# A change to a kernel

A Trainium2 kernel in raw Bass. Each change is traced through the code before it is run; then its result is given, and at the end why.

## The inputs

From the reference program:

~~~python
D_MODEL = 1024
BATCH = 1
SEQ = 256
DEPTH = 2
N_MIXERS = 2
GRID_W = 64
Q_BLOCK = 128
EPS = 1e-6
A_HEAD_DIM = 64
A_N_HEADS = D_MODEL // (2 * A_HEAD_DIM)
A_ROT = A_HEAD_DIM // 4
ROPE_THETA_1D = 500000.0
B_HEAD_DIM = 128
B_N_HEADS = D_MODEL // B_HEAD_DIM
B_N_KV = max(1, B_N_HEADS // 4)
B_GROUP = B_N_HEADS // B_N_KV
ROPE_THETA_AXIAL = 10000.0
D_FF = -(-8 * D_MODEL // (3 * 256)) * 256
N_A_LAYERS = (DEPTH + 1) // 2
N_B_LAYERS = DEPTH // 2
DEPTH_2 = 1
GMLP_WIDTH = 768
GMLP_GROUPS = 4
GMLP_GROUP_DIM = GMLP_WIDTH // GMLP_GROUPS
GMLP_CHUNK = 128
HEAD_DIM = 64
HEADS_PER_GROUP = 4
DILATED_GROUPS = ((128, 1), (512, 4), (2048, 16))
N_ATTN_GROUPS = 3
N_ATTN_HEADS = N_ATTN_GROUPS * HEADS_PER_GROUP
ATTN_WIDTH = N_ATTN_HEADS * HEAD_DIM
ATTN_OUT_WIDTH = HEADS_PER_GROUP * HEAD_DIM
ATTN_BLOCK = 128
ROPE_THETA = 500000.0
ROT_DIM = HEAD_DIM // 4
N_BRANCHES = 2
IN_WIDTH = 2 * GMLP_WIDTH + 3 * ATTN_WIDTH + N_BRANCHES * D_MODEL
D_FF_2 = 2816
def setup_inputs(seed=0):
    out = dict(first_inputs(seed))
    for name, value in second_inputs(seed + 1).items():
        if name != "x":
            out[name + "_2"] = value
    return out
def setup_inputs(seed=0):
    import zlib
    import numpy as np
    out = dict(_drawn_inputs(seed))
    spreads = {}
    factors = {'ada_b': 2.785,
     'norm1_g': 8.0,
     'norm2_g': 5.829,
     'a_lam_q1': 3.585,
     'a_lam_k1': 8.0,
     'a_lam_q2': 8.0,
     'a_subln_g': 8.0,
     'b_qnorm_g': 8.0,
     'b_knorm_g': 8.0,
     'mix_norm_g_2': 4.736,
     'gmlp_norm_g_2': 8.0,
     'ffn_norm_g_2': 10.926,
     'conv_b_2': 31.464,
     'final_norm_g_2': 8.064}
    for name, (base, spread) in spreads.items():
        noise = np.random.default_rng([zlib.crc32(name.encode()), seed]).standard_normal(out[name].shape)
        drawn = base * np.exp(spread * noise) if base else spread * noise
        out[name] = __import__('jax').numpy.asarray(drawn.astype(out[name].dtype))
    for name, factor in factors.items():
        out[name] = (out[name] * factor).astype(out[name].dtype)
    return out
~~~

## The kernel

This version passes the check below. Parts that the changes do not touch are left out, as marked.

~~~python
import math
from contextlib import ExitStack
import numpy as np
import concourse.bass as bass
from concourse import mybir
F32 = mybir.dt.float32
F32R = mybir.dt.float32r
I32 = mybir.dt.int32
ALU = mybir.AluOpType
ACT = mybir.ActivationFunctionType
AX = mybir.AxisListType
P = 128
D = 1024
S = 256
T = S // P
KD = D // P
FF = 2816
KF = FF // P
CH = 512
HC = CH // 2
# ... lines 21 to 28 left out
QKV_A, WO_A, IN_0, OUT_0, QKV_B, WO_B, IN_1, OUT_1 = 0, 24, 32, 76, 98, 110, 118, 162
IN_C, TAIL_C, BR_A, BR_B, OUT_C, UP_C, DOWN_C, END = 184, 228, 230, 236, 238, 246, 290, 312
RAW = 4
SPL = 6
LOOP = 8
TILES_A = [(c, u) for u0 in (0, 2) for c in range(3) for u in (u0, u0 + 1)] + [(c, u) for c in range(3, 6) for u in range(4)]
BANKS_A = (0, 1, 2, 1, 0, 1)
CHUNK_DONE_A = {7: 0, 9: 1, 11: 2, 15: 3, 19: 4, 23: 5}
BANKS_FREE_A = {12: 2, 20: 4}
ADA_SLOTS = 4
EARLY = 10
# ... lines 40 to 50 stand in the diff
LOAD_BEFORE = {**FOLD_AFTER, 30: 25, 31: 26, 32: 28, 33: 29, 34: 30, 35: 30, 36: 31, 37: 32, 38: 32, 39: 33}
DIRECT = (30, 31)
# ... lines 53 to 58 stand in the diff
SHARED_WITH = {4: 0, 6: 4, 7: 6, 9: 7, 10: 3}
QK_STEPS_A = {13: 0, 14: 1, 15: 2, 16: 3, 18: 4, 19: 5, 20: 6, 21: 7}
LEAD, LEAD_EV, AHEAD = 3, 2, 2
SCORE_BANKS_A = (0, 4, 0, 2, 0, 2, 0, 2)
PAIR_BANKS_A = (6, 6, 4, 6)
PV_BANKS_A = (5, 7, 5, 7, 5, 7, 5, 7)
# ... lines 65 to 71 stand in the diff
def pieces_done(o, t, p):
    first = sum(4 if n == 3 else 2 * len(pieces(n)) for n in range(o))
    if o == 3:
# ... lines 75 to 78 left out
HALF = D // 2
# ... lines 80 to 89 left out
def at(const, turn=None, per=0):
    return const if turn is None else const + turn * per
def cols(start, turn, per, size):
    first = start if turn is None else start + turn * per
    return slice(first, first + size)
def program(nc, x_in, c_in, ada_w, ada_b, norm1_g, norm2_g, a_w_qkv, a_w_o, lq1, lk1, lq2, lk2,
# ... lines 96 to 99 left out
    with ctx:
        def sem(name):
            return ctx.enter_context(nc.semaphore(name))
        def sb(name, shape, dt=F32):
            return ctx.enter_context(nc.sbuf_tensor(name, shape, dt))
        raw = sb("raw", [P, RAW, 2, CH])
        ada = sb("ada", [P, ADA_SLOTS, 2, CH])
        w_hi = sb("w_hi", [P, SPL, 2, CH], F32R)
        w_lo = sb("w_lo", [P, SPL, 2, CH], F32R)
        h_hi = sb("h_hi", [P, KD, S], F32R)
        h_lo = sb("h_lo", [P, KD, S], F32R)
        x = sb("x", [P, T, D])
        ident = sb("ident", [P, P])
        ones = sb("ones", [P, P])
# ... lines 114 to 119 left out
        ada_acc = sb("ada_acc", [P, 2, CH])
        gate_row = sb("gate_row", [P, D])
# ... lines 122 to 132 left out
        def at_p(name, shape, first, dt=F32):
            return nc.alloc_sbuf_tensor_at(name, shape, dt, offset=p_base + 4 * first)
# ... lines 135 to 141 left out
        att = at_u("att", [P, T, D], 8192)
# ... lines 143 to 152 left out
        y_c = at_u("y_c", [P, T, D], 7680)
        gmlp_row = at_u("gmlp_row", [P, 768], 9728)
        early = at_u("early", [P, EARLY, 2, CH], 0)
        ada_u = at_u("ada_u", [P, D], 10240)
        rope_tc = at_u("rope_tc", [P, T, 24, 16], 10496)
        proj = at_p("proj", [P, T, W2_COLS], 0)
        xn = at_p("xn", [P, T, D], 0)
        square_d = at_p("square_d", [P, 4, P], 2048)
        square_a = at_p("square_a", [P, T, 10, P], 2560)
        hf = at_p("hf", [P, KD, S], 2048)
        hf_mod = at_p("hf_mod", [P, KD // 2, S], 4096)
        xs = at_p("xs", [P, T, D], 2048)
        res = at_p("res", [P, 2 * T, CH], 4096)
        act_s = at_p("act_s", [P, 2, T, HC], 6144)
        act_u = at_p("act_u", [P, 2, T, HC], 7168)
        av = at_p("av", [P, 2, T, CH], 6144)
        conv_t = at_p("conv_t", [P, 2, 2, S], 8192)
        row = at_p("row", [P, D], 9216)
        ada_late = at_p("ada_late", [P, D], 8192)
        ada_row = at_p("ada_row", [P, D], 9216)
        same_lane = at_p("same_lane", [P, 4, 32], 10240)
        block_sums = at_p("block_sums", [P, 32], 10368)
        stage_v = at_p("stage_v", [P, 3, P], 10752)
        lam_v = at_p("lam_v", [P, 4, 64], 11136)
        w_sp = at_p("w_sp", [P, 4, P], 9216)
        freq_row = at_p("freq_row", [P, 8], 11392)
        pos_i = at_p("pos_i", [P, T], 11400, I32)
        pos_f = at_p("pos_f", [P, T], 11408)
        ang = at_p("ang", [P, T, 8], 11416)
# ... lines 182 to 187 stand in the diff
        product = proj[:, :, 1536 + D:3072]
        merged_b = at_p("merged_b", [P, 2 * T, CH], W2_COLS)
        bank = [ctx.enter_context(nc.psum_tensor(f"bank{n}", [P, CH], F32)) for n in range(8)]
# ... lines 191 to 197 left out
        hi_done = sem("hi_done")
        lo_done = sem("lo_done")
        mm_done = sem("mm_done")
        ada_done = sem("ada_done")
# ... lines 202 to 224 left out
        hf_ok = sem("hf_ok")
        h_hi_ok, h_lo_ok = sem("h_hi_ok"), sem("h_lo_ok")
        res_ok = sem("res_ok")
# ... lines 228 to 233 stand in the diff
        u_t = sem("u_t")
        u_hi_ok, u_lo_ok = sem("u_hi_ok"), sem("u_lo_ok")
        av_ok, av_t, conv_ok, gelu_ok, cu_ok, c_hi, c_lo = (
# ... lines 237 to 274 left out
        def _(sp):
            def slot_free(m, turn=None):
# ... lines 277 to 280 left out
                if m >= RAW:
                    sp.wait_ge(lo_done, m - RAW + 1)
            def load_wide(m, w, u, c0, turn=None, n=CH, per=2 * CH):
# ... lines 284 to 296 left out
            def load_ada(a):
# ... lines 298 to 300 left out
                if a in (14, 15):
                    sp.wait_ge(ada_done, a - 14 + 3)
                if a - ADA_SLOTS in DIRECT:
                    sp.wait_ge(direct_done, DIRECT.index(a - ADA_SLOTS) + 1)
                elif a >= 18:
                    sp.wait_ge(ada_done, folded(a - ADA_SLOTS + 1))
# ... lines 307 to 386 left out
            for t in range(T):
                sp.wait_ge(out_d, t + 1)
                sp.dma_start(out[0, t * P:(t + 1) * P, HALF:D], xn[:, t, HALF:D]).then_inc(stored, 16)
            sp.wait_ge(stored, 32 * T)
        def acc_of(g):
            if g in (1, 8):
                return gate_row[:] if g == 1 else ada_late[:]
            if g in (2, 5):
                return ada_u[:]
            return ada_row[:] if g in (3, 10) else ada_acc[:].rearrange("p a n -> p (a n)")
# ... lines 397 to 399 left out
        def _(pool):
            power = [0]
            nc.gpsimd.memset(ident[:], 0.0).then_inc(const_ok, 1)
            nc.gpsimd.memset(ones[:], 1.0).then_inc(const_ok, 1)
# ... lines 404 to 407 left out
            def bias_row(g):
# ... lines 409 to 412 left out
                nc.gpsimd.memset(acc_of(g), 0.0).then_inc(bias_zero, 1)
                pool.wait_ge(bias_zero, n + 1)
                pool.dma_start(acc_of(g)[0:1], ada_b[layer:layer + 1, j * D:(j + 1) * D]).then_inc(bias_in, 16)
# ... lines 416 to 424 left out
            def norm(v):
                for t in range(T):
                    pool.wait_ge((sq0, sq1)[t], v + 1)
                    inv_sqrt(t, 1, D).then_inc(rstd_ok, 1)
            def root(r, with_y=False):
# ... lines 430 to 433 left out
                for t in range(T):
                    mean, after, mean_y, after_y, first, second = (stat[:, c:c + 1] for c in (
# ... lines 436 to 449 left out
            pool.wait_ge(ada_done, 8)
# ... lines 451 to 460 left out
            pool.wait_ge(ada_done, 12)
# ... lines 462 to 475 left out
            pool.wait_ge(gate_mm, 2)
# ... lines 477 to 479 left out
            pool.wait_ge(mm_done, OUT_0 + 14)
# ... lines 481 to 503 left out
            pool.wait_ge(mm_done, IN_1 + 4)
# ... lines 505 to 508 left out
            pool.wait_ge(mm_done, IN_C)
# ... lines 510 to 514 left out
            pool.wait_ge(mm_done, UP_C + 4)
# ... lines 516 to 519 left out
        def _(act):
            def split(m, turn=None):
                if m >= END:
                    return
                m = at(m, turn, LOOP)
                act.wait_ge(raw_in[m % RAW], 32 * (m // RAW + 1))
                if m >= SPL:
                    act.wait_ge(mm_done, m - SPL + 1)
                nc.scalar.activation(w_hi[:, m % SPL], raw[:, m % RAW], ACT.Copy).then_inc(hi_done, 1)
# ... lines 529 to 531 left out
            def scale(t):
                act.wait_ge(rstd_ok, t + 1)
                nc.scalar.activation(xn[:, t], x[:, t], ACT.Copy, scale=stat[:, RSTD + t:RSTD + t + 1]).then_inc((xn0, xn1)[t], 1)
            def operand(v, column=None):
                for kk in range(4):
                    if v in AFFINE:
                        act.wait_ge(hf_ok, 4 * OLD[v] + kk + 1)
                        nc.scalar.activation(h_hi[:, 2 * kk:2 * kk + 2], hf[:, 2 * kk:2 * kk + 2], ACT.Copy).then_inc(h_hi_ok, 1)
                    else:
                        act.wait_ge(t_done, 4 * TURNED[v] + kk + 1)
                        nc.scalar.activation(h_hi[:, 2 * kk:2 * kk + 2], bank[4 + kk][:].rearrange("p (k s) -> p k s", k=2),
                                             ACT.Copy, scale=1.0 if column is None else column).then_inc(h_hi_ok, 1)
            def part_square(r, t, n):
                act.wait_ge(part_x, 4 * r + (2 * n + t if r == 3 else 2 * t + n) + 1)
                span = slice(n * HALF, (n + 1) * HALF)
# ... lines 547 to 550 left out
                else:
                    nc.scalar.activation(xs[:, t, span], x[:, t, span], ACT.Square, scale=1 / 32, accum_out=mean).then_inc(part_sx, 1)
# ... lines 553 to 559 left out
            def part_operand(o, t, p, gain=None, shift=None):
# ... lines 561 to 563 left out
                if gain is None:
                    nc.scalar.activation(h_hi[:, k0:k1, tok], bank[4 + 2 * p + t][:].rearrange("p (k s) -> p k s", s=P),
                                         ACT.Copy).then_inc(half_hi, 1)
# ... lines 567 to 616 left out
            def gate_half(n, h):
                act.wait_ge(gate_mm, 2 * n + h + 1)
                nc.scalar.activation(gate_row[:, h * CH:(h + 1) * CH], bank[GATE_BANKS_B[h] if n == 2 else 7][:],
                                     ACT.Copy).then_inc(gate_ok, 1)
# ... lines 621 to 639 left out
            for kk in range(4):
                act.wait_ge(t_done, kk + 1)
                nc.scalar.activation(hf[:, 2 * kk:2 * kk + 2], bank[4 + kk][:].rearrange("p (k s) -> p k s", k=2),
                                     ACT.Copy).then_inc(raw_x, 1)
            def high_0(kk):
                act.wait_ge(raw_x, kk + 1)
                act.wait_ge(gain_ok, kk // 2 + 1)
                for k in (2 * kk, 2 * kk + 1):
                    last = nc.scalar.activation(h_hi[:, k], hf[:, k], ACT.Identity, scale=gains[:, k:k + 1],
                                                bias=mod[:, k:k + 1])
                last.then_inc(h_hi_ok, 1)
            act.wait_ge(setup_t, 2)
            nc.scalar.activation(vecs[:], bank[1][:, 0:237], ACT.Copy).then_inc(setup, 1)
            split(0)
            high_0(0)
            high_0(1)
            for m in range(1, SPL + AHEAD):
                split(m)
# ... lines 658 to 668 left out
            def take_chunk_a(c):
                act.wait_ge(mm_done, [m for m, n in CHUNK_DONE_A.items() if n == c][0] + 1)
                for t in range(T):
                    last = nc.scalar.activation(proj[:, t, c * CH:(c + 1) * CH], bank[2 * BANKS_A[c] + t][:], ACT.Copy)
                last.then_inc(evac, 1)
            for m in range(24):
                if m + LEAD in QK_STEPS_A:
                    n = QK_STEPS_A[m + LEAD]
                    act.wait_ge(qk_t, n + 1)
                    nc.scalar.activation(qkT[:, 2 * n:2 * n + 2], bank[4 + n % 4][:].rearrange("p (k s) -> p k s", k=2),
                                         ACT.Copy).then_inc(qk_a, 1)
# ... lines 680 to 685 left out
                if AHEAD <= m < 22:
                    split(QKV_A + SPL + m)
                if m == 8:
                    act.wait_ge(setup_t, 3)
                    nc.scalar.activation(w_spT[:], bank[7][:].rearrange("p (g t) -> p g t", g=4), ACT.Copy).then_inc(setup, 1)
# ... lines 691 to 693 left out
            def high_a(p):
                act.wait_ge(t_done, 4 * TURNED[1] + p + 1)
                nc.scalar.activation(h_hi[:, 2 * p:2 * p + 2], bank[PAIR_BANKS_A[p]][:].rearrange("p (k s) -> p k s", k=2),
                                     ACT.Copy, scale=stat[:, MISC + 6:MISC + 7]).then_inc(h_hi_ok, 1)
            NH = 8
            for i in range(NH + 3):
                if 2 <= i < NH + 2:
                    h = i - 2
                    act.wait_ge(wgt_t, h + 1)
                    nc.scalar.activation(wgtT[:, h % 2], bank[4][:].rearrange("p (k s) -> p k s", k=2),
# ... lines 704 to 714 stand in the diff
                    for t in range(T):
                        last = nc.scalar.activation(att[:, t, h * P:(h + 1) * P], bank[PV_BANKS_A[h]][:, t * P:(t + 1) * P],
                                                    ACT.Square, scale=stat[:, RDEN + 4 * h + t:RDEN + 4 * h + t + 1],
                                                    accum_out=stat[:, SS + 2 * h + t:SS + 2 * h + t + 1])
                    last.then_inc(o_sq, 1)
            for m in range(WO_A, IN_0 - SKEW):
                split(m + SPL)
                if m < WO_A + 2:
                    high_a(2 + m - WO_A)
# ... lines 724 to 729 stand in the diff
                    last = nc.scalar.activation(act_s[:, b, t], bank[2 * b + t][:, 0:HC], ACT.Silu)
                last.then_inc(s_act, 1)
            def u_high(f, c, b, turn=None):
                act.wait_ge(u_t, at(NCH_FF * f + c + 1, turn, 2))
                nc.scalar.activation(u_hi[:, cols(2 * c, turn, 4, 2), :], bank[4 + b][:].rearrange("p (k s) -> p k s", k=2),
                                     ACT.Copy).then_inc(u_hi_ok, 1)
            def feed_forward(base, f, gate_n):
                for j in range(4):
                    split(base + SPL + j)
                silu(base, f, 0, 0)
                for turn in range(5):
                    for j in range(LOOP):
# ... lines 742 to 747 stand in the diff
                            gate_half(gate_n, (8 * turn + j - 18) // 4)
                for k in range(KF - SKEW):
                    if k == 3:
                        u_high(f, NCH_FF - 1, 0)
                    split(base + 4 * NCH_FF + SPL + k)
# ... lines 753 to 755 left out
                    if f == 1 and k in (15, 17):
                        gate_half(gate_n, (k - 15) // 2)
            feed_forward(IN_0, 0, 1)
            boundary(1, 1, QKV_B, gains, mod[:, 48:56])
            act.wait_ge(part_x, 4 * 1 + 4)
            gate(2)
            def take_chunk_b(n):
                act.wait_ge(mm_done, QKV_B + 4 * n + 4)
                c = CHUNKS_B[n]
                for t in range(T):
                    last = nc.scalar.activation(proj[:, t, c * CH:(c + 1) * CH], bank[n % 2 * 2 + t][:], ACT.Copy)
# ... lines 767 to 774 left out
            def take_queries(p):
                act.wait_ge(qk_t, 8 + 1 + p + 1)
                nc.scalar.activation(qkT[:, 2 * p:2 * p + 2], bank[4 + (2 * p + 1 if p == 0 else 2 * p) % 3][:].rearrange(
                    "p (k s) -> p k s", k=2), ACT.Copy).then_inc(qk_a, 1)
# ... lines 779 to 788 left out
            def take_probs(i):
# ... lines 790 to 792 left out
                nc.scalar.activation(probT_b[:, i % 2], bank[4 + i % 3][:].rearrange("p (k s) -> p k s", k=2),
                                     ACT.Copy).then_inc(wgt_ev, 1)
            def high_b(p):
# ... lines 796 to 802 stand in the diff
                split(QKV_B + SPL + m)
                if m == 5:
# ... lines 805 to 812 stand in the diff
            take_chunk_b(2)
            take_probs(0)
            take_probs(1)
# ... lines 816 to 821 left out
            split(QKV_B + SPL + 9)
# ... lines 823 to 825 left out
            split(QKV_B + SPL + 10)
# ... lines 827 to 831 left out
            split(QKV_B + SPL + 11)
            split(WO_B + SPL)
            take_probs(6)
            take_probs(7)
            split(WO_B + 1 + SPL)
            high_b(3)
            split(WO_B + 2 + SPL)
            split(WO_B + 3 + SPL)
# ... lines 840 to 842 left out
            def take_columns(c, b):
                act.wait_ge(mm_done, IN_C + 4 * (c + 1))
                for t in range(T):
                    last = nc.scalar.activation(proj[:, t, c * CH:(c + 1) * CH], bank[2 * b + t][:], ACT.Copy,
                                                scale=stat[:, ROOT_Y + t:ROOT_Y + t + 1])
                last.then_inc(evac, 1)
            for m in range(16):
                split(IN_C + SPL + m)
# ... lines 851 to 883 left out
            def y_high(j):
                act.wait_ge(y_t, j + 1)
                to = y_hi[:, 2 * j:2 * j + 2] if j < 3 else h_hi[:, 6:8]
                nc.scalar.activation(to, bank[(6, 7, 5, 4)[j]][:].rearrange("p (k s) -> p k s", k=2),
                                     ACT.Copy).then_inc(y_hi_ok, 1)
            for m in range(16, 46):
                if m in QK_STEPS:
                    f = 2 * (m - QK_STEPS[0]) + 1
                    act.wait_ge(c_qkt, f + 1)
                    nc.scalar.activation(qkT[:, 2 * f:2 * f + 2], bank[4 + f % 4][:].rearrange("p (k s) -> p k s", k=2),
                                         ACT.Copy).then_inc(c_qka, 1)
# ... lines 895 to 901 left out
                if m in (35, 39, 43):
                    act.wait_ge(mm_done, IN_C + m + 1)
# ... lines 904 to 915 left out
            act.wait_ge(mm_done, TAIL_C + 2)
# ... lines 917 to 936 left out
            def take_first():
                act.wait_ge(mm_done, UP_C + 4)
# ... lines 939 to 944 left out
            def c_high(c, b, turn=None):
                act.wait_ge(cu_ok, at(c + 1, turn, 2))
                nc.scalar.activation(u_hi[:, cols(2 * c, turn, 4, 2), :], conv_t[:, b], ACT.Copy).then_inc(c_hi, 1)
# ... lines 948 to 979 left out
        def _(v_):
# ... lines 981 to 986 left out
            def low(m, turn=None):
                if m >= END:
                    return
                m = at(m, turn, LOOP)
                v_.wait_ge(hi_done, m + 1)
                ve.tensor_tensor(w_lo[:, m % SPL], raw[:, m % RAW], w_hi[:, m % SPL].bitcast(F32),
                                 ALU.subtract).then_inc(lo_done, 1)
                if m in TAKE_AFTER:
                    take_vector(TAKE_AFTER[m])
                for a, q in FOLD_AFTER.items():
                    if q == m:
                        fold(a)
            def fold(a):
# ... lines 1000 to 1003 left out
                if k == 0:
                    if g in SHARED_WITH:
                        v_.wait_ge(ada_red, COLUMN[SHARED_WITH[g]] + 1)
                    if g:
                        v_.wait_ge(ada_done, folded(a))
                    if g in GATES:
                        v_.wait_ge(bias_in, 16 * (GATES.index(g) + 1))
                        ve.scalar_tensor_tensor(out=acc, in0=w, scalar=cond[:, 0:1], in1=acc, op0=ALU.mult,
                                                op1=ALU.add).then_inc(ada_done, 1)
                    else:
                        ve.tensor_scalar(acc, w, cond[:, 0:1], None, ALU.mult).then_inc(ada_done, 1)
                else:
                    v_.wait_ge(ada_done, folded(a))
                    last = ve.scalar_tensor_tensor(out=acc, in0=w, scalar=cond[:, k:k + 1], in1=acc, op0=ALU.mult, op1=ALU.add)
                    if k < 7 or g not in BY_BLOCKS:
                        last.then_inc(ada_done, 1)
                    else:
# ... lines 1021 to 1023 left out
                        ve.tensor_reduce(block_sums[:], w.rearrange("p (b r) -> p b r", r=32), AX.X, ALU.add).then_inc(ada_done, 1)
# ... lines 1025 to 1040 left out
            def operand(v, gain=None, shift=None, column=None, then=None):
# ... lines 1042 to 1047 left out
                for kk in range(4):
# ... lines 1049 to 1054 left out
                    v_.wait_ge(h_hi_ok, 4 * OLD[v] + kk + 1)
# ... lines 1056 to 1064 left out
                    last.then_inc(h_lo_ok, 1)
                    if then is not None:
                        then(kk)
            def part_residual(r, s, done, t, n, gated=None, banks=(0, 1, 2, 3)):
# ... lines 1069 to 1071 left out
                else:
                    v_.wait_ge(mm_done, done)
                span = slice(n * HALF, (n + 1) * HALF)
# ... lines 1075 to 1080 left out
                ve.tensor_tensor(x[:, t, span], more, x[:, t, span], ALU.add).then_inc(part_x, 1)
# ... lines 1082 to 1111 left out
            def part_operand(o, t, p, gain=None, shift=None):
                k0, k1 = pieces(o)[p]
                n = pieces_done(o, t, p)
                tok = slice(t * P, (t + 1) * P)
                hi, lo = h_hi[:, k0:k1, tok], h_lo[:, k0:k1, tok]
                if shift is not None:
# ... lines 1118 to 1121 left out
                    ve.tensor_tensor(lo, hf[:, k0:k1, tok], hi.bitcast(F32), ALU.subtract).then_inc(half_lo, 1)
                    return
                v_.wait_ge(half_hi, n)
                if gain is None:
                    ve.tensor_tensor(lo, bank[4 + 2 * p + t][:].rearrange("p (k s) -> p k s", s=P),
                                     hi.bitcast(F32), ALU.subtract).then_inc(half_lo, 1)
                    return
                for k in range(k0, k1):
                    last = ve.scalar_tensor_tensor(out=h_lo[:, k, tok], in0=bank[4 + p][:, k % 2 * S + t * P:k % 2 * S + (t + 1) * P], scalar=gain[:, k:k + 1],
                                                   in1=h_hi[:, k, tok].bitcast(F32), op0=ALU.mult, op1=ALU.subtract)
# ... lines 1132 to 1156 left out
            def modulate(h):
# ... lines 1158 to 1166 left out
                for kk in (2 * h, 2 * h + 1):
                    v_.wait_ge(raw_x, kk + 1)
                    for k in (2 * kk, 2 * kk + 1):
# ... lines 1170 to 1175 stand in the diff
                                     h_hi[:, 2 * kk:2 * kk + 2].bitcast(F32), ALU.subtract).then_inc(h_lo_ok, 1)
                    if kk == 0:
                        low(0)
# ... lines 1179 to 1203 left out
            def minus_lambda_end():
                v_.wait_ge(setup, 4)
                link(ve.tensor_tensor(neg_lam, stat[:, MISC + 5:MISC + 6], stat[:, MISC + 4:MISC + 5], ALU.subtract))
                link(ve.tensor_scalar(neg_lam, neg_lam, LAM_INIT, None, ALU.subtract))
                link(ve.tensor_scalar(stat[:, MISC + 6:MISC + 7], vecs[:, SUB_V:SUB_V + 1], 1.0 - LAM_INIT, None, ALU.mult))
            def angles():
# ... lines 1210 to 1215 left out
                for q, quarter in enumerate((math.pi / 2, 0.0)):
# ... lines 1217 to 1219 left out
                    link(ve.tensor_scalar(n, n, ROUND, None, ALU.subtract))
# ... lines 1221 to 1269 left out
            for m in range(21):
# ... lines 1271 to 1280 left out
                if m:
                    low(QKV_A + SPL + m)
# ... lines 1283 to 1287 left out
            def low_a(p):
                v_.wait_ge(h_hi_ok, 4 * OLD[1] + p + 1)
                ve.scalar_tensor_tensor(out=h_lo[:, 2 * p:2 * p + 2], in0=bank[PAIR_BANKS_A[p]][:].rearrange("p (k s) -> p k s", k=2),
                                        scalar=stat[:, MISC + 6:MISC + 7], in1=h_hi[:, 2 * p:2 * p + 2].bitcast(F32),
                                        op0=ALU.mult, op1=ALU.subtract).then_inc(h_lo_ok, 1)
# ... lines 1293 to 1308 left out
            low(QKV_A + SPL + 21)
            low_a(1)
            scale_a(5)
            low(QKV_A + SPL + 22)
            scale_a(6)
            scale_a(7)
            low(QKV_A + SPL + 23)
# ... lines 1316 to 1318 left out
            def gains_2():
                take_vector(4)
                make_gains(N2_V, 4)
# ... lines 1322 to 1327 stand in the diff
                    last = ve.tensor_tensor(act_u[:, b, t], bank[2 * b + t][:, HC:CH], act_s[:, b, t], ALU.mult)
                last.then_inc(u_ok, 1)
            def u_low(f, c, b, turn=None):
                v_.wait_ge(u_hi_ok, at(NCH_FF * f + c + 1, turn, 2))
                ve.tensor_tensor(u_lo[:, cols(2 * c, turn, 4, 2), :], bank[4 + b][:].rearrange("p (k s) -> p k s", k=2),
                                 u_hi[:, cols(2 * c, turn, 4, 2), :].bitcast(F32), ALU.subtract).then_inc(u_lo_ok, 1)
            def feed_forward(base, f):
                for j in range(4):
                    low(base + SPL + j)
                glu(f, 0, 0)
                for turn in range(5):
                    for j in range(LOOP):
# ... lines 1340 to 1345 stand in the diff
                    if k == 3:
                        u_low(f, NCH_FF - 1, 0)
                    low(base + 4 * NCH_FF + SPL + k)
# ... lines 1349 to 1355 left out
            boundary(1, 1, 1, QKV_B, gains, mod[:, 48:56], gated=1, before=gains_3)
# ... lines 1357 to 1376 left out
            def turn(p, part):
                v_.wait_ge(evac, 7 + part)
                rotate_b(2 * p, 2 * p + 2, 0).then_inc(rope_ok, 1)
# ... lines 1380 to 1405 left out
            def low_b(p):
                v_.wait_ge(h_hi_ok, 4 * OLD[4] + p + 1)
                ve.tensor_tensor(h_lo[:, 2 * p:2 * p + 2], bank[7][:].rearrange("p (k s) -> p k s", k=2),
                                 h_hi[:, 2 * p:2 * p + 2].bitcast(F32), ALU.subtract).then_inc(h_lo_ok, 1)
# ... lines 1410 to 1416 stand in the diff
                    squares_b(8, 10)
                    link(rotate_b(8, 10, 1))
# ... lines 1419 to 1434 stand in the diff
            max_b(3)
            norm_b(2)
            squares_b(4, 8)
            norm_b(3)
            take_queries(2)
# ... lines 1440 to 1446 left out
            take_queries(3)
            low(QKV_B + SPL + 9)
            max_b(6)
            max_b(7)
            low(QKV_B + SPL + 10)
# ... lines 1452 to 1454 left out
            low(QKV_B + SPL + 11)
# ... lines 1456 to 1489 left out
            def y_low(j):
                v_.wait_ge(y_hi_ok, j + 1)
                to, hi = (y_lo[:, 2 * j:2 * j + 2], y_hi[:, 2 * j:2 * j + 2]) if j < 3 else (h_lo[:, 6:8], h_hi[:, 6:8])
                ve.tensor_tensor(to, bank[(6, 7, 5, 4)[j]][:].rearrange("p (k s) -> p k s", k=2), hi.bitcast(F32),
                                 ALU.subtract).then_inc(y_lo_ok, 1)
# ... lines 1495 to 1542 left out
            def gated_a(t, n):
                if 2 * n + t < 3:
                    v_.wait_ge(part_a, 2 * n + t + 1)
                else:
                    v_.wait_ge(mm_done, BR_B)
                span = slice(n * HALF, (n + 1) * HALF)
                ve.tensor_tensor(merged[:, t, span], bank[2 * n + t][:], proj[:, t, 3840 + n * CH:3840 + (n + 1) * CH],
                                 ALU.mult)
            def merge(t, n):
                if 2 * n + t < 3:
                    v_.wait_ge(part_mm, 3 * 4 + 2 * n + t + 1)
                else:
                    v_.wait_ge(mm_done, OUT_C)
                span = slice(n * HALF, (n + 1) * HALF)
                link(ve.tensor_tensor(product[:, t], bank[4 + 2 * n + t][:], proj[:, t, 4864 + n * CH:4864 + (n + 1) * CH],
                                      ALU.mult))
                ve.tensor_tensor(merged[:, t, span], merged[:, t, span], product[:, t], ALU.add).then_inc(merge_ok, 1)
# ... lines 1560 to 1577 left out
            def conv(c, b, turn=None):
                if c:
                    v_.wait_ge(mm_done, UP_C + 4 * (c + 1))
# ... lines 1581 to 1604 left out
            def c_low(c, b, turn=None):
                v_.wait_ge(c_hi, at(c + 1, turn, 2))
                ve.tensor_tensor(u_lo[:, cols(2 * c, turn, 4, 2), :], conv_t[:, b],
                                 u_hi[:, cols(2 * c, turn, 4, 2), :].bitcast(F32), ALU.subtract).then_inc(c_lo, 1)
# ... lines 1609 to 1629 left out
            def rows_of(t, n):
                part_residual(5, 6, END, t, n, banks=DOWN_BANKS)
                v_.wait_ge(part_x, 4 * 5 + 2 * t + n + 1)
                span = slice(n * HALF, (n + 1) * HALF)
                ve.tensor_tensor(xs[:, t, span], x[:, t, span], row[:, span], ALU.mult).then_inc(rowed, 1)
# ... lines 1635 to 1646 left out
        def _(pe):
            mm = nc.tensor.matmul
            def wide(m, u, b, v, turn=None, wait_operand=False, wait_1=None):
                if wait_operand:
                    pe.wait_ge(h_lo_ok, 4 * OLD[v] + u + 1)
                m = at(m, turn, LOOP)
                pe.wait_ge(lo_done, m + 1)
# ... lines 1654 to 1663 left out
                last.then_inc(mm_done, 1)
            def tall(m, a_hi, a_lo, k, first, last_k, order=(0, 1), banks=(0, 1, 2, 3)):
                pe.wait_ge(lo_done, m + 1)
# ... lines 1667 to 1674 left out
                last.then_inc(mm_done, 1)
            def half_tall(m, a_hi, a_lo, k, n, first=False):
                pe.wait_ge(lo_done, m + 1)
# ... lines 1678 to 1684 left out
                if n == 0:
                    last.then_inc(mm_done, 1)
            def first_wide(m0, o, src, beside=None):
                for t in range(T):
                    for u in range(4):
# ... lines 1690 to 1695 left out
                        pe.wait_ge(lo_done, m0 + u + 1)
# ... lines 1697 to 1702 left out
                        if t == T - 1:
                            last.then_inc(mm_done, 1)
            def part_tall(m0, a_hi, a_lo, k0, count, t, n, base=0, only=False, last_k=True, wait_low=None, mid=None,
                          banks=(0, 1, 2, 3)):
                for j in range(count):
# ... lines 1708 to 1711 left out
                    pe.wait_ge(lo_done, m0 + j + 1)
# ... lines 1713 to 1718 left out
                    if (t, n) == (T - 1, 1):
                        last.then_inc(mm_done, 1)
# ... lines 1721 to 1776 left out
            def reduce_vector(g):
                pe.wait_ge(ada_done, folded(8 * (g + 1)))
                if g:
                    pe.wait_ge(ada_col, COLUMN[g])
                if g in BY_BLOCKS:
                    pe.wait_ge(lane_ok, 8)
                    mm(bank[6][:, 0:32], same_lane[:].rearrange("p a n -> p (a n)"), block_sums[:], start=True,
                       stop=True).then_inc(ada_red, 1)
                    return
                for q in range(8):
                    last = mm(bank[0 if g == 0 else 6][:, 64 * q:64 * q + 64], acc_of(g)[:, q * P:(q + 1) * P], ones[:, 0:64],
                              start=True, stop=True)
                last.then_inc(ada_red, 1)
            def direct(a, q0):
# ... lines 1791 to 1793 left out
                for q in range(q0, q0 + 4):
                    last = mm(bank[6][:, 64 * q:64 * q + 64], tile.rearrange("p a n -> p (a n)")[:, q * P:(q + 1) * P],
# ... lines 1796 to 1798 left out
            def add_folded(g, q0):
                pe.wait_ge(ada_done, folded(8 * (g + 1)))
                for q in range(q0, q0 + 4):
                    last = mm(bank[6][:, 64 * q:64 * q + 64], acc_of(g)[:, q * P:(q + 1) * P], ones[:, 0:64], start=False,
# ... lines 1803 to 1808 left out
            def gate(n, h):
                g = GATES[n]
                if h == 0:
                    pe.wait_ge(ada_done, folded(8 * (g + 1)))
                if n == 2:
# ... lines 1814 to 1819 stand in the diff
            nc.tensor.transpose(bank[5][:, 0:KD], c_rows[:], ident[0:KD, 0:KD]).then_inc(setup_t, 1)
            transposes(0, xn)
            pe.wait_ge(vec_in, 16 * VECS)
            nc.tensor.transpose(bank[1][:, 0:53], stage_v[0:53, 0, :], ident[0:53, 0:53])
            nc.tensor.transpose(bank[1][:, CONV_V:CONV_V + 88], stage_v[0:88, 1, :], ident[0:88, 0:88])
            nc.tensor.transpose(bank[1][:, ADAB_V:ADAB_V + 96], stage_v[0:96, 2, :], ident[0:96, 0:96]).then_inc(setup_t, 1)
            reduce_vector(0)
# ... lines 1827 to 1833 stand in the diff
                if m == 4:
                    reduce_vector(1)
                if m == 7:
                    pe.wait_ge(setup_p, 1)
# ... lines 1838 to 1848 left out
            def scores_a(i):
# ... lines 1850 to 1860 left out
                for t in range(T):
                    for c in range(2):
                        last = mm(bank[SCORE_BANKS_A[i] + c][:, t * S:(t + 1) * S], qkT[64 * c:64 * c + 64, i, t * P:(t + 1) * P],
# ... lines 1864 to 1878 left out
            def pair_a(p):
# ... lines 1880 to 1882 left out
                if p in (1, 3):
                    pe.wait_ge(h_lo_ok, 4 * OLD[1] + (p + 1) // 2)
# ... lines 1885 to 1909 left out
            def out_a(k):
                if k == 0:
                    pe.wait_ge(exp_ok, NH)
                pe.wait_ge(h_lo_ok, 4 * OLD[1] + k // 2 + 1)
# ... lines 1914 to 1947 left out
            last_tall(WO_A + KD - SKEW, h_hi, h_lo, KD - SKEW, between=lambda: reduce_vector(4),
                      after_first=lambda: gate(0, 1),
                      mid=lambda: half_transposes(0, 0, xn),
                      wait_low=lambda j: pe.wait_ge(h_lo_ok, 4 * OLD[1] + 2 + j // 2 + 1))
# ... lines 1952 to 2024 left out
            def times_v_b(p):
                if p == 0:
                    pe.wait_ge(gate_ok, 6)
                else:
                    pe.wait_ge(h_lo_ok, 4 * OLD[4] + p)
# ... lines 2030 to 2036 left out
            def tall_b(k):
                if k == 0:
                    pe.wait_ge(evac, 9)
                pe.wait_ge(h_lo_ok, 4 * OLD[4] + k // 2 + 1)
# ... lines 2041 to 2080 left out
            for t in range(T):
                for n in range(2):
                    last = part_tall(WO_B + KD - SKEW, h_hi, h_lo, KD - SKEW, SKEW, t, n, 0,
                                     mid=(lambda: half_transposes(2, 0, xn)) if (t, n) == (T - 1, 1) else None,
                                     wait_low=lambda j: pe.wait_ge(h_lo_ok, 4 * OLD[4] + 2 + j // 2 + 1))
# ... lines 2086 to 2156 left out
            for m in range(24, 47):
# ... lines 2158 to 2180 left out
                elif m < 46:
                    j = m - 44
                    pe.wait_ge(lo_done, IN_C + m + 1)
# ... lines 2184 to 2194 left out
                    last.then_inc(mm_done, 1)
# ... lines 2196 to 2234 left out
            def up(c, u):
# ... lines 2236 to 2238 left out
                pe.wait_ge(lo_done, m + 1)
# ... lines 2240 to 2247 left out
                last.then_inc(mm_done, 1)
# ... lines 2249 to 2295 left out
~~~

## The check

Each version is built for the chip and then run in the instruction-level simulator with its race detector on. The run must end, and the outputs must be finite and agree with the reference within bounds. A version can fail by a data race, a semaphore race, a deadlock, NaN or inf, wrong values, a read of memory that it has not written, or a refusal by the build. The simulator fills memory that was never written with NaN and refuses most reads of bytes that still belong to an earlier tile.

## Change 1, to the kernel above

~~~diff
--- before.py
+++ after.py
@@ -40,11 +40,11 @@
 VECTORS = 12
 def fold_table():
     after = dict(zip(range(16, 30), (8, 9, 10, 11, 12, 14, 15, 16, 18, 19, 20, 22, 23, 24)))
-    after.update({32: 27, 33: 28, 34: 28, 35: 28, 36: 31, 37: 31, 38: 31, 39: 31})
+    after.update({32: 27, 33: 27, 34: 28, 35: 28, 36: 29, 37: 31, 38: 31, 39: 31})
     for a0, q0 in ((40, 39), (48, 52), (56, 65), (64, 78)):
         after.update({a0 + n: q0 + n * 4 // 3 for n in range(8)})
     after.update(dict(zip(range(72, 80), (88, 89, 90, 91, 92, 93, 94, 95))))
-    after.update(dict(zip(range(80, 88), (98, 99, 104, 105, 112, 115, 116, 118))))
+    after.update(dict(zip(range(80, 88), (98, 99, 104, 105, 105, 115, 116, 118))))
     after.update({88 + n: 130 + 3 * n for n in range(8)})
     return after
 FOLD_AFTER = fold_table()
@@ -53,6 +53,8 @@
 REDUCE_AFTER = {59: 6, 72: 7, 93: 9}
 TAKE_AFTER = {68: 6, 81: 7, 99: 9}
 GATES = (2, 5, 8, 11)
+SPLIT_GATES = {1: 0, 3: 1}
+HI_STEP, LO_STEP = (8, 26), (10, 28)
 GATE_BANKS_B = (2, 3)
 BY_BLOCKS = (6, 7, 9)
 COLUMN = {g: n for n, g in enumerate(g for g in range(VECTORS) if g not in GATES)}
@@ -65,7 +67,7 @@
 def folded(a):
     return a - sum(d < a for d in DIRECT)
 CHUNKS_B = (2, 0, 1)
-K_STEP_B, K_SCALE_STEP_B = 3, 5
+K_STEP_B, K_SCALE_STEP_B = 3, 4
 SKEW = 4
 def pieces(o):
     return ((0, 4), (4, 8)) if o == 4 else ((0, 2), (2, 4), (4, 6), (6, 8))
@@ -182,6 +184,9 @@
         ang_n = at_p("ang_n", [P, T, 2, 8], 11432)
         ang_r = at_p("ang_r", [P, T, 2, 8], 11464)
         c_rows = at_p("c_rows", [KD, P], 11504)
+        ones_r = at_p("ones_r", [P, P], 11632, F32R)
+        gate_hi = at_p("gate_hi", [P, D], 2048, F32R)
+        gate_lo = at_p("gate_lo", [P, D], 3072, F32R)
         y_hi = at_p("y_hi", [P, 6, S], 0, F32R)
         y_lo = at_p("y_lo", [P, 6, S], W2_COLS, F32R)
         merged = proj[:, :, 1536:1536 + D]
@@ -228,6 +233,7 @@
         x_ok = sem("x_ok")
         evac = sem("evac")
         gate_mm, gate_ok = sem("gate_mm"), sem("gate_ok")
+        ones_ok, gate_hi_ok, gate_lo_ok = sem("ones_ok"), sem("gate_hi_ok"), sem("gate_lo_ok")
         bias_zero, bias_in = sem("bias_zero"), sem("bias_in")
         s_act = sem("s_act")
         u_ok = sem("u_ok")
@@ -704,11 +710,11 @@
                                          ACT.Copy).then_inc(wgt_ev, 1)
                 if 2 <= i < NH:
                     exp_a(i)
+                if i == 9:
+                    split(QKV_A + SPL + 22)
+                    split(QKV_A + SPL + 23)
                 if i in (8, 9):
                     high_a(i - 8)
-                if i == 10:
-                    split(QKV_A + SPL + 22)
-                    split(QKV_A + SPL + 23)
                 if i >= 3:
                     h = i - 3
                     act.wait_ge(pv_ok, h + 1)
@@ -724,6 +730,10 @@
                 if m >= WO_A + 2:
                     gate_half(0, m - WO_A - 2)
             boundary(0, 0, IN_0, gains, mod[:, 24:32])
+            nc.scalar.activation(ones_r[:], ones[:], ACT.Copy).then_inc(ones_ok, 1)
+            def gate_high(n):
+                act.wait_ge(ada_done, 8 * (GATES[n] + 1))
+                nc.scalar.activation(gate_hi[:], acc_of(GATES[n]), ACT.Copy).then_inc(gate_hi_ok, 1)
             def silu(base, f, c, b, turn=None):
                 act.wait_ge(mm_done, at(base + 4 * (c + 1), turn, LOOP))
                 for t in range(T):
@@ -742,6 +752,8 @@
                         if j % 4 == 3:
                             u_high(f, j // 4, j // 4, turn)
                         split(base + 4 + SPL + j, turn)
+                        if 8 * turn + j == HI_STEP[f]:
+                            gate_high(gate_n)
                         if j % 4 == 3:
                             silu(base, f, 1 + j // 4, 1 - j // 4, turn)
                         if f == 0 and 8 * turn + j in (18, 22):
@@ -796,7 +808,7 @@
                 act.wait_ge(pv_ok, 8 + p + 1)
                 nc.scalar.activation(h_hi[:, 2 * p:2 * p + 2], bank[7][:].rearrange("p (k s) -> p k s", k=2),
                                      ACT.Copy).then_inc(h_hi_ok, 1)
-            for m in range(8):
+            for m in range(7):
                 if m == 3:
                     take_chunk_b(0)
                     squares_b(8, 10, (1,), 0)
@@ -805,8 +817,9 @@
                     nc.scalar.activation(stat[:, MISC + 1:MISC + 2], half[:, 0:1], ACT.Exp)
             take_chunk_b(1)
             squares_b(0, 4, (0, 1), 1)
+            split(QKV_B + SPL + 7)
+            take_queries(0)
             split(QKV_B + SPL + 8)
-            take_queries(0)
             exp_b(0)
             exp_b(1)
             take_queries(1)
@@ -1170,6 +1183,7 @@
                         last = ve.tensor_scalar(hf_mod[:, k % 4], hf[:, k], gains[:, k:k + 1], mod[:, k:k + 1],
                                                 ALU.mult, ALU.add)
                     last.then_inc(hf_ok, 1)
+                for kk in (2 * h, 2 * h + 1):
                     v_.wait_ge(hf_ok, kk + 1)
                     v_.wait_ge(h_hi_ok, kk + 1)
                     ve.tensor_tensor(h_lo[:, 2 * kk:2 * kk + 2], hf_mod[:, 2 * kk % 4:2 * kk % 4 + 2],
@@ -1322,6 +1336,9 @@
                 low(IN_0)
                 low(IN_0 + 1)
             boundary(0, 0, 0, IN_0, gains, mod[:, 24:32], gated=0, before=gains_2)
+            def gate_low(n):
+                v_.wait_ge(gate_hi_ok, SPLIT_GATES[n] + 1)
+                ve.tensor_tensor(gate_lo[:], acc_of(GATES[n]), gate_hi[:].bitcast(F32), ALU.subtract).then_inc(gate_lo_ok, 1)
             def glu(f, c, b, turn=None):
                 v_.wait_ge(s_act, at(NCH_FF * f + c + 1, turn, 2))
                 for t in range(T):
@@ -1340,6 +1357,8 @@
                         if j % 4 == 3:
                             u_low(f, j // 4, j // 4, turn)
                         low(base + 4 + SPL + j, turn)
+                        if 8 * turn + j == LO_STEP[f]:
+                            gate_low(1 + 2 * f)
                         if j % 4 == 3:
                             glu(f, 1 + j // 4, 1 - j // 4, turn)
                 for k in range(KF - SKEW):
@@ -1410,7 +1429,7 @@
             def take_queries(p):
                 v_.wait_ge(qk_t, 8 + 1 + p + 1)
                 ve.tensor_copy(qkT[:, 2 * p:2 * p + 2], bank[4 + 2 * p % 3][:].rearrange("p (k s) -> p k s", k=2)).then_inc(qk_d, 1)
-            for m in range(8):
+            for m in range(7):
                 if m == K_STEP_B:
                     v_.wait_ge(table_ok, 1)
                     v_.wait_ge(evac, 7)
@@ -1419,16 +1438,17 @@
                 if m == K_SCALE_STEP_B:
                     scale_keys()
                 low(QKV_B + SPL + m)
+            turn(0, 1)
             v_.wait_ge(qk_t, 8 + 1)
             ve.tensor_copy(qkT[:, 8:10], bank[4][:].rearrange("p (k s) -> p k s", k=2)).then_inc(qk_d, 1)
-            turn(0, 1)
             turn(1, 1)
-            low(QKV_B + SPL + 8)
+            low(QKV_B + SPL + 7)
             query_scales(1)
             max_b(0)
             max_b(1)
             norm_b(0)
             norm_b(1)
+            low(QKV_B + SPL + 8)
             max_b(2)
             turn(2, 2)
             low_b(0)
@@ -1814,6 +1834,13 @@
                     pe.wait_ge(part_x, 4 * 1 + 2 * h + 2)
                 elif 2 * n + h:
                     pe.wait_ge(gate_ok, 2 * n + h)
+                if n in SPLIT_GATES:
+                    pe.wait_ge(ones_ok, 1)
+                    pe.wait_ge(gate_lo_ok, SPLIT_GATES[n] + 1)
+                    span = slice(h * CH, (h + 1) * CH)
+                    mm(bank[7][:], ones_r[:], gate_hi[:, span], start=True, stop=False)
+                    mm(bank[7][:], ones_r[:], gate_lo[:, span], start=False, stop=True).then_inc(gate_mm, 1)
+                    return
                 mm(bank[GATE_BANKS_B[h] if n == 2 else 7][:], ones[:], acc_of(g)[:, h * CH:(h + 1) * CH], start=True, stop=True).then_inc(gate_mm, 1)
             pe.wait_ge(const_ok, 4)
             pe.wait_ge(c_load, 16)
@@ -1827,7 +1854,25 @@
             def tile_a(m):
                 c, u = TILES_A[m]
                 wide(QKV_A + m, u, BANKS_A[c], 0, wait_operand=True)
-            for m in range(8):
+            def first_tile_a():
+                s = QKV_A % SPL
+                b = BANKS_A[TILES_A[0][0]]
+                pe.wait_ge(h_hi_ok, 1)
+                pe.wait_ge(hi_done, 1)
+                for t in range(T):
+                    for k in range(2):
+                        mm(bank[2 * b + t][:], h_hi[:, k, t * P:(t + 1) * P], w_hi[:, s, k], start=(k == 0), stop=False)
+                pe.wait_ge(h_lo_ok, 1)
+                for t in range(T):
+                    for k in range(2):
+                        mm(bank[2 * b + t][:], h_lo[:, k, t * P:(t + 1) * P], w_hi[:, s, k], start=False, stop=False)
+                pe.wait_ge(lo_done, 1)
+                for t in range(T):
+                    for k in range(2):
+                        last = mm(bank[2 * b + t][:], h_hi[:, k, t * P:(t + 1) * P], w_lo[:, s, k], start=False, stop=False)
+                last.then_inc(mm_done, 1)
+            first_tile_a()
+            for m in range(1, 8):
                 if m == 4:
                     pe.wait_ge(raw_x, 4)
                 tile_a(m)
~~~

### Trace

1. The hunks, in order.
   - `fold_table`: folds 33, 36 and 84 move earlier (after low 27, 29 and 105). `LOAD_BEFORE` takes the new 84.
   - Constants: `SPLIT_GATES = {1: 0, 3: 1}`, `HI_STEP = (8, 26)`, `LO_STEP = (10, 28)`; `K_SCALE_STEP_B` 5 to 4.
   - Buffers `ones_r` (p words 11632 to 11759), `gate_hi` (2048 to 3071), `gate_lo` (3072 to 4095), F32R.
   - Semaphores `ones_ok`, `gate_hi_ok`, `gate_lo_ok`.
   - ACT, attention A: splits 28 and 29 move from i=10 to i=9, ahead of `high_a(1)`.
   - ACT: `ones_r` copy, `gate_high`, and its call in `feed_forward`.
   - ACT, layer B: loop of 7, split 111 after chunk 1, `take_queries(0)` before split 112.
   - Vector: `modulate` split into two loops; `gate_low` and its call; layer B lows 111 and 112 moved, `turn(0, 1)` before the key copy.
   - PE: split gate matmuls into bank 7; `first_tile_a` replaces tile 0.

2. Fold 33 after low 27. `LOAD_BEFORE[33]` is 29, so its load stands behind the weight loads up to 28, which need `lo_done` 28-4+1 = 25, reached at low 24. Its slot needs fold 29, which follows low 24. Both precede low 27, so this move cannot stall.

3. Fold 36 after low 29. Its load stands before weight 31, behind weight 30 (`lo_done` 27) and behind loads 34 and 35, which need `direct_done` 1 and 2. Could the direct matmuls come too late? Folds 34 and 35 stay after low 28 and already need those loads, so low 29 is past them. Slot 0 needs fold 32, after low 27. Closed. Fold 84 after low 105 needs slot 0 freed by fold 80, after low 98; closed as well.

4. `modulate`. For h=0 the first loop writes `hf_mod` slots 0 to 3, then the second subtracts pairs 0 and 1. For h=1 the writes reuse slots 0 to 3 after both subtractions of h=0. Four slots hold one half exactly. `low(0)` needs `hi_done` 1, and ACT issues `split(0)` before `high_0(0)`, so nothing circles.

5. ACT at i=9. Split 28 needs `mm_done` 23, split 29 needs 24: the QKV tiles 22 and 23. Raw 29 needs `lo_done` 26, which the vector loop of 21 trips reaches (its last low is 26). Neither needs `high_a(1)`.

6. `first_tile_a`. Tile 0 is (0, 0) in banks 0 and 1; `start=(k == 0)` opens each bank once and `stop` stays False, since u = 1 to 3 follow. It may begin at `h_hi_ok` 1. Is bank 1 still being read as `vecs`, or bank 0 as vector 0? ACT's `vecs` copy precedes `high_0(0)`, which also waits on `gain_ok`; the gains need the vector engine to have used that data, though the exact lines inside `modulate` are left out. `lo_done` 1 guards `w_lo`, `h_lo_ok` 1 guards `h_lo`. No fault is visible.

7. Space and legality of the new buffers. `gate_hi` and `gate_lo` cover the words of `hf` and `xs` (2048 to 4095). Boundary users of those words feed operands whose matmuls complete before `silu` proceeds on `mm_done`, and ACT's next writes there follow `gate_half`, which waits on `gate_mm`. `ones_r` starts where `c_rows` ends (11504 + 128 = 11632); the region's own limit is left out. Each split gate matmul writes 512 fp32, one bank.

8. Semaphore value in `gate_high`: `act.wait_ge(ada_done, 8 * (GATES[n] + 1))`. For n=1, `GATES[1]` is 5, so the threshold is 48. Does `ada_done` count all folds? No: `DIRECT = (30, 31)` never go through `fold` (the table has 16 to 29, then 32 on), and the other waits use `folded(8 * (g + 1))`. `folded(48)` = 48 - 2 = 46. Gate 5 is complete at 46; 48 needs folds 48 and 49 too.

9. When do those occur? `after.update({a0 + n: q0 + n * 4 // 3 ...})` with (48, 52) puts fold 48 after low 52 and fold 49 after low 53. Fold 47 follows low 39 + 28 // 3 = 48.

10. Where does ACT stand? For f=0 the call is at 8·turn + j = 8, turn 1, j=0, right after `split(base + 4 + SPL + j, turn)` = split(32+4+6+8) = split 50. So `hi_done` is 51 at that point. Split 51 comes only after `gate_high` returns.

11. The vector engine: `low(m)` waits `hi_done` m+1. With `hi_done` 51 it can finish low 50 at most; low 51 needs 52. Folds done by then are those up to 47, giving `ada_done` 46, which agrees with fold 48's own `v_.wait_ge(ada_done, folded(a))` = 46. ACT waits for 48, the vector engine waits for ACT's split 51. Neither moves. In fact the vector engine cannot pass LO_STEP 10 either, since low 52 precedes `gate_low`.

12. Could another line raise `ada_done`? The printed increments are all inside `fold`, one per fold; the `BY_BLOCKS` case, for g in (6, 7, 9), increments once through its `tensor_reduce`, and is later. The second use settles the count: `GATES[3]` is 11, threshold 96, while 96 - 2 = 94 folds exist in all. That wait can never be met.

13. Layer B, briefly. Split 111 needs `mm_done` 106, the same as chunk 1's own wait. `turn(0, 1)` waits `evac` 8, which ACT reaches before split 111. Low 112 waits for split 112, which now follows `take_queries(0)`, itself fed by `turn(0, 1)`. The PE lines between are left out; no cycle shows in the printed ones. This code stands after the stall anyway.

14. Weighing: steps 2 to 7 leave no fault visible in the printed lines. Steps 8 to 11 give a cycle certain on every schedule, met in the first feed-forward: ACT holds at `ada_done` 48, the vector engine at `hi_done` 52, and PE and the loads run dry behind them. The forecast is a hang, with the f=1 threshold of 96 as a second unreachable wait.

Verdict before the run: it deadlocks (chance of passing: 3 in 100).

### Result

The version deadlocked.

~~~text
DeadlockException: Deadlock detected!
simulate(): machine quiescent with 43 timeline(s) still parked — deadlock:
  core 0 I-1171: parked on SemWait { wait: SyncWait { sync_type: semaphore, id: 120, ant_name: Some("mm_done"), wait_mode: sem_ge_imm, wait_value: Some(90), wait_reg: None }, receive_overhead_ns: 8 }
  core 0 I-1658: parked on SemWait { wait: SyncWait { sync_type: semaphore, id: 121, ant_name: Some("ada_done"), wait_mode: sem_ge_imm, wait_value: Some(48), wait_reg: None }, receive_overhead_ns: 8 }
  core 0 I-327: parked on SemWait { wait: SyncWait { sync_type: semaphore, id: 119, ant_name: Some("lo_done"), wait_mode: sem_ge_imm, wait_value: Some(52), wait_reg: None }, receive_overhead_ns: 0 }
  core 0 I-3478: parked on SemWait { wait: SyncWait { sync_type: semaphore, id: 118, ant_name: Some("hi_done"), wait_mode: sem_ge_imm, wait_value: Some(52), wait_reg: None }, receive_overhead_ns: 7 }
  core 0 I-6062: parked on SemWait { wait: SyncWait { sync_type: semaphore, id: 165, ant_name: Some("u_ok"), wait_mode: sem_ge_imm, wait_value: Some(4), wait_reg: None }, receive_overhead_ns: 29 }
[cut]
~~~

## Trying a fix

Steps 8 to 11 found this fault. `ada_done` 48 is the threshold of `gate_high` for n=1, while `hi_done` 52 is low 51's wait. The message is cut. The repair must supply `folded`: 46 here and, by the same line, 94 instead of step 12's 96.

~~~diff
--- before.py
+++ after.py
@@ -733,5 +733,5 @@
             nc.scalar.activation(ones_r[:], ones[:], ACT.Copy).then_inc(ones_ok, 1)
             def gate_high(n):
-                act.wait_ge(ada_done, 8 * (GATES[n] + 1))
+                act.wait_ge(ada_done, folded(8 * (GATES[n] + 1)))
                 nc.scalar.activation(gate_hi[:], acc_of(GATES[n]), ACT.Copy).then_inc(gate_hi_ok, 1)
             def silu(base, f, c, b, turn=None):
~~~

Fold 47 follows low 48 and ACT has issued split 50, so 46 is reachable. For n=3, fold 95 follows low 151 and the call follows split 154, so 94 is reachable. The threshold still covers every fold of its gate. The remaining risk is code first run after the stall: reuse of `gate_hi` words, the layer B reordering, and rounding through F32R. No printed line shows a fault there, so a pass is likely. Chance of passing: 88 in 100.

The patched version passed the check.

The run confirms that `folded` in `gate_high` ends the deadlock; the patched version was not run on a chip. The patch cures the fault: the wait is 46 for n=1 and 94 for n=3, each a complete gate. It gives up no part of the change. The same line serves both gates, so no other place needs mending. The forecast's worries did not show in the check, though no hunk was tested alone.

## Why change 1 failed

The rule that decides the case comes from the code: a threshold on `ada_done` may count only increments that occur, and the two tiles of `DIRECT` bring none. Before the change ACT had no such wait here. The gate matmul read the accumulator directly, behind PE's own `pe.wait_ge(ada_done, folded(8 * (g + 1)))`. A chip would hang too, since each engine runs its own stream and blocks on the semaphore (not run).

The trace in hindsight. The verdict was right, by the real cause. Steps 8 to 11 decided it; in step 8 the clause that the other waits use `folded(8 * (g + 1))` is too wide. Some printed waits are plain, as `pool.wait_ge(ada_done, 8)` and `sp.wait_ge(ada_done, a - 14 + 3)`, and others fold another index, as `folded(a)`. The plain ones have thresholds below the skipped tiles, so the count of 46 against 48 stands.

Steps 6, 7 and 13 rested partly on left-out lines: the body of `modulate`, the boundary code and the PE lines of layer B. The patched version keeps all those changes and passes, which settles those doubts for the simulator only.

Step 12's second unreachable wait, 96 against 94, was not reached in the failing run. The patched version does not have it, because the same `folded` call covers both gates.

To carry over. When a change adds a wait on a counter that skips some items, recount the increments that actually occur before that point and compare with the existing waits on it; here the printed ones whose thresholds lie past the skipped tiles pass through `folded`, while the plain ones, such as `pool.wait_ge(ada_done, 8)`, lie below them. Then check whether the missing increments ever occur, and if they do, whether they lie behind the waiting engine's own later work.
